# A change to a kernel

A Trainium2 kernel in raw Bass. Each change is traced through the code before it is run; then its result is given, and at the end why.

## The inputs

From the reference program:

~~~python
D_MODEL = 1024
BATCH = 1
SEQ = 512
DEPTH = 1
PLE_DIM = 256
NSA_HEADS = 8
NSA_KV_GROUPS = 2
NSA_REP = NSA_HEADS // NSA_KV_GROUPS
NSA_HEAD_DIM = 64
NSA_WIDTH = NSA_HEADS * NSA_HEAD_DIM
CMP_BLOCK = 32
CMP_STRIDE = 16
SEL_BLOCK = 64
N_SEL = 16
WINDOW = 512
SEL_Q_CHUNK = 16
MLA_HEADS = 8
Q_LORA = 256
KV_LORA = 128
QK_NOPE = 64
QK_ROPE = 32
V_DIM = 64
MLA_WIDTH = MLA_HEADS * V_DIM
ROPE_THETA = 10000.0
MAX_POS_OFFSET = 4096
D_FF = 2816
CONV_WIDTH = 3
Q_BLOCK = 128
EPS = 1e-6
NEG = -1e30
BIG = 1e9
IN_SIZES = (NSA_WIDTH, 6 * NSA_KV_GROUPS * NSA_HEAD_DIM, 3 * NSA_HEADS, Q_LORA, KV_LORA, QK_ROPE, 2 * D_MODEL)
N_IN = NSA_WIDTH + 6 * NSA_KV_GROUPS * NSA_HEAD_DIM + 3 * NSA_HEADS + Q_LORA + KV_LORA + QK_ROPE + 2 * D_MODEL
D_MIX = D_MODEL
HEAD_DIM = 64
D_HYENA = D_MIX // 2
D_FOURIER = D_MIX - D_HYENA
N_HYENA_HEADS = D_HYENA // HEAD_DIM
N_FOURIER_GROUPS = D_FOURIER // HEAD_DIM
N_MIX_HEADS = N_HYENA_HEADS + N_FOURIER_GROUPS
SHORT_CONV = 3
def setup_inputs(seed=0):
    out = dict(first_inputs(seed))
    for name, value in second_inputs(seed + 1).items():
        if name != "x":
            out[name + "_2"] = value
    return out
def setup_inputs(seed=0):
    import zlib
    import numpy as np
    out = dict(_drawn_inputs(seed))
    spreads = {}
    factors = {'nsa_pos_k': 5.247,
     'nsa_ck_b1': 8.0,
     'nsa_cv_b1': 3.381,
     'b_conv': 2.717,
     'norm1_g_2': 3.368,
     'conv_b_2': 3.219,
     'f_b_in_2': 4.641,
     'f_b_mid_2': 3.717,
     'f_freq_2': 5.31,
     'mix_g_2': 4.229,
     'norm2_g_2': 4.277,
     'b_group_2': 4.987,
     'b_router_2': 7.997,
     'final_g_2': 2.947}
    for name, (base, spread) in spreads.items():
        noise = np.random.default_rng([zlib.crc32(name.encode()), seed]).standard_normal(out[name].shape)
        drawn = base * np.exp(spread * noise) if base else spread * noise
        out[name] = jnp.asarray(drawn.astype(out[name].dtype))
    for name, factor in factors.items():
        out[name] = (out[name] * factor).astype(out[name].dtype)
    return out
~~~

## The kernel

This version passes the check below. Parts that the changes do not touch are left out, as marked.

~~~python
from contextlib import ExitStack
import numpy as np
import concourse.bass as bass
from concourse import mybir
F32 = mybir.dt.float32
F32R = mybir.dt.float32r
BF16 = mybir.dt.bfloat16
I32 = mybir.dt.int32
ALU = mybir.AluOpType
ACT = mybir.ActivationFunctionType
AX = mybir.AxisListType
P = 128
T = 512
NT = T // P
D = 1024
ND = D // P
EPS = 1e-6
NEG = -1e30
HEADS = 8
DH = 64
# ... lines 21 to 25 left out
N_EXP = 32
CH = 512
RING = 12
N_PAIR = N_EXP // 2
ROWS = P // 2
BLOCKS = T // ROWS
N_OVER = 2 * T // ROWS
CHUNK = 4 * 1024
# ... lines 34 to 48 left out
W_DFTK = W_TIME + 1
W_DFT = W_DFTK + 2
# ... lines 51 to 58 stand in the diff
HALF_ROOT = 0.5 ** 0.5
SIGNAL_ORDER = [0, 2, 1, 3]
PART_ORDER = [0, 2, 1, 3]
# ... lines 62 to 71 stand in the diff
SPLIT_TILES = [first + m for first, count, _ in SPLIT.values() for m in range(count)]
SPLIT_ROWS = [(name, k) for name in ("w_o", "down") for k in range(SPLIT[name][1])]
# ... lines 74 to 79 left out
for _n, _w in COLS:
    COL[_n] = (_at, _at + _w)
# ... lines 82 to 88 stand in the diff
    CST[_n] = (_at, _at + _w)
    _at += _w
# ... lines 91 to 93 left out
w_used w_high w_low rows_low hT_low nsa_hi nsa_lo mla_hi mla_lo mask_in at_rinv at_b at_r at_rc at_acc h_high h_back cols_in ident_in x_in0 x_in1 x_in2 x_in3 tab_in g_in decay_in out_st
dve_chain proj_fm_ev proj_mla_ev proj_v_ev cmp_blocks cmp_gelu cmp_kv cmp_ready mla_stat mla_func mla_norm mla_tr mla_tr_ev mla_up mla_dve mla_act q_rope shift_in qk_in cs_pe cs_act cs_dve at_s at_max at_exp at_tr at_ev_dve at_ev_act at_pv at_o mg_sig mg_ev up_conv up_dve
up_gelu up_g ple_mm ple_ev pg_mm pg_sig in2_lin in2_conv in2_f z_ready f_in flt_mm flt_act flt_dve
# ... lines 97 to 103 stand in the diff
def interleaved(post, norm):
    return [(post, 0), (post, 1), (norm, 0), (post, 2), (norm, 1), (post, 3), (norm, 2), (norm, 3)]
RMS = [("n1", i) for i in range(NT)] + interleaved("p1", "n2") + [("p2", i) for i in range(NT)] + interleaved("p3", "n3") \
    + [(n, i) for n in ("n4", "n5") for i in range(NT)]
TURNS = {}
_at = 0
for _n, _w in (("n1", 8), ("n2", 8), ("x2", 8), ("n3", 8), ("z", 4), ("x0", 4), ("y2", 8)):
    TURNS[_n] = (_at, _w)
    _at += _w
def build(nc, W, EX, x, cols, csts, cmp_tab, pos, grows, pT, fconst, fwout, decay, frow, out):
    ctx = ExitStack()
    with ctx:
# ... lines 116 to 123 left out
        S = {n: sem(n) for n in SEMS}
        landed = [sem(f"w_landed{s}") for s in range(RING)]
        chunk_in = [landed[0], landed[4], landed[8]] + [sem(f"chunk_in{c}") for c in range(3, 6)]
        pb = ctx.enter_context(nc.psum_tensor("banks", [P, 8, 512], F32))
        ring = sb("ring", [P, RING, 1024])
        X = sb("resid", [P, NT, D])
        hT_r, hT = two_views("hT", [P, ND, T])
        colt_r, colt = two_views("colt", [P, N_COLS])
        cst = sb("cst", [P, N_CST])
        grow = sb("grow", [P, D])
        junk = sb("junk", [P, 1024])
        st = sb("st", [P, 640])
        posi = sb("posi", [P, NT], I32)
        arena_r, arena = two_views("arena", [P, 27360])
        idx = sb("idx", [P, N_PAIR * BLOCKS], I32)
# ... lines 139 to 141 left out
        over = sb("over", [1, 3 * N_OVER], I32)
        at_in = [sb(f"at_in{q}", [P, 1], I32) for q in range(2)]
        at_tok, at_p = sb("at_tok", [P, 1]), sb("at_p", [P, 1])
        rows = nc.dram_tensor("rows", (T, D), F32).ap()
# ... lines 146 to 148 left out
        def cs(name):
            return cst[:, CST[name][0]:CST[name][1]]
        def ar(off, n):
            return arena[:, off:off + n]
        def ar3(off, a, b):
            return arena[:, off:off + a * b].rearrange("p (a b) -> p a b", a=a)
        ident = cs("ident")
# ... lines 156 to 201 left out
        spread = [ar(26336, 512)] * 11 + [junk[:, 0:512]]
# ... lines 203 to 210 left out
        def plain(ap):
            return ap.bitcast(F32)
        def ar_r(off, n):
            return arena_r[:, off:off + n]
# ... lines 215 to 236 left out
                act.wait_ge(S["w_used"], tile_n - 4)
# ... lines 238 to 247 left out
        def low_pool(pool, name, first=0, end=None):
# ... lines 249 to 253 left out
        def split_dve(dve, chain, name, src, first=0, end=None):
            for k in range(first, SPLIT[name][1] if end is None else end):
                n = SPLIT_ROWS.index((name, k))
                if n >= 2:
                    before, at = SPLIT_ROWS[n - 2]
# ... lines 259 to 262 left out
        def split_features(pe, name, m, bank, high, low, turn, first=0):
# ... lines 264 to 281 left out
        def split_tokens(pe, name, done, pairs, ready, high=None, low=None, order=None):
# ... lines 283 to 300 left out
            for q in range(2):
                ready(q)
                for k in range(2):
# ... lines 304 to 307 left out
                    if q == 1:
                        last.then_inc(S["w_used"], 1)
            for k in range(2, K - 2):
# ... lines 311 to 313 left out
                last.then_inc(S["w_used"], 1)
# ... lines 315 to 319 left out
                one(K - 1, i).then_inc(done, 1)
# ... lines 321 to 329 stand in the diff
        x0t = ar3(8192, NT, CH)
# ... lines 331 to 351 left out
        YB = ar3(10240, 4, CH)
# ... lines 353 to 375 stand in the diff
            if not spared(b, c):
                return chunk(c)[:, a:end]
            for place, first, last in PLACES[c]:
# ... lines 379 to 387 stand in the diff
        def y2_bank(b):
# ... lines 389 to 394 left out
        def tr_wait(eng, n):
            eng.wait_ge(S["copied_dve"], sum(TURNS[n]) // 2)
            eng.wait_ge(S["copied_act"], sum(TURNS[n]) // 2)
        def formed(eng, stage, j):
            before, count, first, tiles = BANKS[stage]
            if j == count - 1:
                eng.wait_ge(S["w_used"], first + tiles)
            else:
                eng.wait_ge(S["tf_mm"], before + j + 1)
        def signal(stage, j):
            before, count, first, tiles = BANKS[stage]
            return (S["w_used"], tiles) if j == count - 1 else (S["tf_mm"], 1)
        def opening(b):
            return isinstance(b, int) and b < 2
        def second_pool(pool):
# ... lines 410 to 415 left out
            pool.dma_start(ar(14336, 2048), decay).then_inc(S["decay_in"], 16)
# ... lines 417 to 438 left out
            for n, g in enumerate(SIGNAL_ORDER):
                pool.wait_ge(S["prod_ready"], n + 1)
                TT(YA[:, g, :], prod[n % 2][:, 0, :], prod[n % 2][:, 1, :], ALU.subtract)
                TT(YB[:, g, :], prod[n % 2][:, 2, :], prod[n % 2][:, 3, :], ALU.add).then_inc(S["y_ready"], 1)
# ... lines 443 to 470 stand in the diff
                with pool.Fori(0, N_OVER // 2) as turn:
                    for q in range(2):
                        valid = pool.value_load(over[0:1, bass.ds(turn * 2 + q, 1)], min_val=0, max_val=1)
# ... lines 474 to 507 stand in the diff
                        sp.wait_ge(done[c // 2], (b - 1 if spared(b - 1, c) else b) * (2 if c >= 4 else 1))
                        sp.dma_start(chunk(c), EX[b * 6 + c, :, :]).then_inc(chunk_in[c], 16)
            sp.wait_ge(S["over_ready"], 1)
            some = sp.value_load(over[0:1, 0:1], min_val=0, max_val=1)
            with sp.If(some > 0):
                with sp.Fori(0, N_OVER // 2) as turn:
                    for q in range(2):
                        valid = sp.value_load(over[0:1, bass.ds(turn * 2 + q, 1)], min_val=0, max_val=1)
                        with sp.If(valid > 0):
                            first = sp.value_load(over[0:1, bass.ds(turn * 2 + (q + 2 * N_OVER), 1)], min_val=0,
                                                  max_val=6 * (N_PAIR - 1))
                            for c in range(6):
                                if c >= 4:
                                    sp.wait_ge(done[2], turn * 4 + 2 * (N_PAIR + q))
                                else:
                                    sp.wait_ge(done[c // 2], turn * 2 + (N_PAIR + q))
                                sp.dma_start(chunk(c), EX[bass.ds(first + c, 1), :, :]).then_inc(chunk_in[c], 16)
# ... lines 525 to 528 left out
        def second_pe(pe):
            used = S["w_used"]
# ... lines 531 to 664 left out
            def out2(k, i):
                w, b = parts("out2", k), OUT2_ORDER[k]
                rows = (y2_high(b), out2_low[:, b, :])
# ... lines 668 to 691 left out
            for k in range(5):
                out2(k, 0).then_inc(S["w_used"], 1)
# ... lines 694 to 696 left out
            last.then_inc(S["w_used"], 1)
# ... lines 698 to 703 left out
            def logits(i):
# ... lines 705 to 711 stand in the diff
            out2_weights(7)
            for i in range(NT):
                last = out2(6, i)
                if i == NT - 1:
                    last.then_inc(S["w_used"], 1)
# ... lines 717 to 730 stand in the diff
            for i in range(NT):
# ... lines 732 to 734 left out
            for j in range(NT):
# ... lines 736 to 751 stand in the diff
                    pe.wait_ge(S["added"], (b - 2) * NT + 3)
                pe.wait_ge(S["x_ev_dve"], b + 1)
# ... lines 754 to 760 stand in the diff
                    if spared(b, v):
                        pe.wait_ge(S["spare_in"], 16 * sum(len(places) for places in PLACES))
                        continue
                    left = 1 if v in SPARE and (not isinstance(b, int) or b > SPARE[v]) else 0
                    pe.wait_ge(chunk_in[v], b * 16 + 16 * ((landings(4 * v) if v < 3 else 0) + 1 - left))
# ... lines 766 to 773 left out
            def turn_hidden(b):
                pe.wait_ge(S["ex_hid"], b + 1)
# ... lines 776 to 782 stand in the diff
                if not isinstance(b, int) or b >= 1:
                    pe.wait_ge(S["y_lo"], b * 2)
                if isinstance(b, int) and b >= 1:
# ... lines 786 to 800 left out
            def place(b, tiles):
                pe.wait_ge(S["spread"], b + 1)
# ... lines 803 to 806 left out
            def pair_pe(b):
# ... lines 808 to 812 left out
                if isinstance(b, int) and b >= 1:
# ... lines 814 to 825 stand in the diff
            pe.wait_ge(S["added"], (N_PAIR - 1) * NT)
            pe.wait_ge(S["spread"], N_PAIR)
            for h in range(2):
                pe.wait_ge(S["y_lo"], 2 * N_PAIR - 1 + h)
                for i in range(NT):
                    place_one(i, LAST[i][h], h)
            pe.wait_ge(S["over_ready"], 1)
            some = pe.value_load(over[0:1, 0:1], min_val=0, max_val=1)
            with pe.If(some > 0):
                with pe.Fori(0, N_OVER // 2) as turn:
# ... lines 836 to 842 stand in the diff
            tr_act(act, "n3", hT_r, ND, "norm1")
            for n in range(16):
# ... lines 845 to 847 left out
                act.wait_ge(S["w_used"], W_IN2 + n + 1)
# ... lines 849 to 927 left out
            nc.scalar.activation(RT[:, 288:304], RT[:, 272:288], ACT.Exp).then_inc(S["rt_exp"], 1)
            act.wait_ge(S["rt_g"], 2)
# ... lines 930 to 936 stand in the diff
                act.wait_ge(S["ex_gate"], b + 1)
                nc.scalar.activation(sil, pb[:, 0, :], ACT.Silu).then_inc(S["ex_sig"], 1)
            def hidden_act(b, p):
                act.wait_ge(S["h_tr"], b + 1)
                nc.scalar.activation(hbT[:, :, :], pb[:, 2, :].rearrange("p (k c) -> p k c", k=4), ACT.Copy).then_inc(S["h_ev"], 1)
# ... lines 942 to 953 stand in the diff
                square(act, "n5", i, X[:, i, :])
                root(act, "n5", i)
            act.wait_ge(S["over_ready"], 1)
            some = act.value_load(over[0:1, 0:1], min_val=0, max_val=1)
            with act.If(some > 0):
                with act.Fori(0, N_OVER // 2) as turn:
                    for q in range(2):
                        valid = act.value_load(over[0:1, bass.ds(turn * 2 + q, 1)], min_val=0, max_val=1)
                        with act.If(valid > 0):
                            act.wait_ge(S["at_out"], turn * 4 + (2 * q + 2))
# ... lines 964 to 967 left out
                for i in range(NT):
                    mean, rt, rstd = rms_columns("n5", i)
                    act.wait_ge(S["rms_ss"], len(RMS) + i)
                    nc.scalar.activation(junk[:, :], X[:, i, :], ACT.Square, scale=1.0 / D ** 0.5, accum_out=mean).then_inc(S["rms_ss"], 1)
                    act.wait_ge(S["rms_ss"], len(RMS) + i + 1)
                    nc.scalar.activation(rt, mean, ACT.Sqrt, bias=cs("eps")).then_inc(S["rms_rt"], 1)
        def second_dve(dve, chain):
            def L(ins):
                link(dve, chain, ins)
            TT, TS, STT = nc.vector.tensor_tensor, nc.vector.tensor_scalar, nc.vector.scalar_tensor_tensor
# ... lines 978 to 1131 left out
            def x_turned(i):
                dve.wait_ge(S["n4_tr"], 2 * i + 1)
                nc.vector.tensor_copy(xT[i][:, 0:4, :], pb[:, 2 * i, :].rearrange("p (k c) -> p k c", k=4)).then_inc(S["n4_ev_dve"], 1)
            def scale_n4(i):
# ... lines 1136 to 1143 stand in the diff
            x_turned(0)
# ... lines 1145 to 1149 left out
            x_turned(2)
# ... lines 1151 to 1157 stand in the diff
            TT(lg, lg, col("r_bias", 0, 36).unsqueeze(1).broadcast_to([P, NT, 36]), ALU.add).then_inc(S["rt_lg"], 1)
# ... lines 1159 to 1171 left out
            TT(by_t(272, 4), glog, gbest.unsqueeze(2).broadcast_to(b4), ALU.subtract).then_inc(S["rt_g"], 1)
# ... lines 1173 to 1184 left out
            TT(RT[:, 304:308], best2, best1, ALU.subtract).then_inc(S["rt_g"], 1)
# ... lines 1186 to 1190 left out
            dve.wait_ge(S["rank_mm"], 1)
# ... lines 1192 to 1194 left out
            rank, block, row, value, column = RT[:, 888:896], RT[:, 904:912], RT[:, 912:920], RT[:, 920:928], RT[:, 928:936]
            L(TS(block, rank, 1.0 / ROWS, 0.5 / ROWS - 0.5, ALU.mult, ALU.add))
            L(TS(block, block, ROUND, None, ALU.add))
            L(TS(block, block, ROUND, None, ALU.subtract))
# ... lines 1199 to 1213 stand in the diff
            L(TS(RT[:, 876:880], RT[:, 308:312], 1.0, None, ALU.add))
            L(TT(RT[:, 872:876], RT[:, 872:876], RT[:, 876:880], ALU.mult))
            L(nc.vector.reciprocal(RT[:, 880:884], RT[:, 872:876]))
            L(TT(RT[:, 884:888], RT[:, 880:884], RT[:, 308:312], ALU.mult))
# ... lines 1218 to 1238 stand in the diff
                    STT(out=y_low[:, h * 512:(h + 1) * 512], in0=pb[:, 3 + h, :], scalar=p, in1=plain(y_high[:, h * 512:(h + 1) * 512]),
                        op0=ALU.mult, op1=ALU.subtract).then_inc(S["y_lo"], 1)
            def add_pair(b, tiles, banks=PLACE):
                for i in tiles:
# ... lines 1243 to 1245 left out
                    first, second = banks[i]
                    half = X[:, i, :].rearrange("p (b c) -> p b c", b=2)
                    TT(half, half, pb[:, first:second + 1:second - first, :], ALU.add).then_inc(S["added"], 1)
# ... lines 1249 to 1256 stand in the diff
            for n in range(2, BLOCKS):
                L(STT(out=extra, in0=most, scalar=float(n * ROWS), in1=extra, op0=ALU.is_gt, op1=ALU.add))
            L(nc.vector.tensor_copy(incl, extra))
            for step in (1, 2, 4, 8):
                L(nc.vector.tensor_copy(alt, incl))
                L(TT(incl[:, step:N_PAIR], alt[:, step:N_PAIR], alt[:, 0:N_PAIR - step], ALU.add))
# ... lines 1263 to 1269 stand in the diff
            L(TT(res[:, 1, :], v, res[:, 1, :], ALU.subtract))
            L(TS(res[:, 3, :], res[:, 3, :], float(N_PAIR - 1), None, ALU.min))
            L(TS(res[:, 1, :], res[:, 1, :], 1.0, float(BLOCKS - 1), ALU.add, ALU.min))
# ... lines 1273 to 1286 stand in the diff
                rest_of_y(b, p_of[:, BLOCKS * b:BLOCKS * b + 1])
                if b == 0:
                    dve.wait_ge(S["over_ready"], 1)
                    some = dve.value_load(over[0:1, 0:1], min_val=0, max_val=1)
            add_pair(N_PAIR - 1, range(NT), LAST)
            with dve.If(some > 0):
                with dve.Fori(0, N_OVER // 2) as turn:
                    for q in range(2):
                        valid = dve.value_load(over[0:1, bass.ds(turn * 2 + q, 1)], min_val=0, max_val=1)
                        with dve.If(valid > 0):
                            b = turn * 2 + (N_PAIR + q)
                            pair_rows(b)
                            dve.wait_ge(S["at_out"], turn * 4 + (2 * q + 2))
                            spread_rows(at_tok[:, 0:1])
                            pair_hidden(b)
# ... lines 1302 to 1308 stand in the diff
            for i in range(NT):
                rstd = inverse_root(dve, chain, "n5", i)
                STT(out=X[:, i, :], in0=X[:, i, :], scalar=rstd, in1=grow[:, :], op0=ALU.mult, op1=ALU.mult).then_inc(S["fin_y"], 1)
# ... lines 1312 to 1317 left out
        def _(sp):
# ... lines 1319 to 1328 stand in the diff
                    sp.dma_start(qTm[at:at + 16, h, :], src[16 * h:16 * h + 16, :]).then_inc(S["qk_in"], 16)
            def k_rows(a, b):
                sp.dma_start(kTm[DH:QK, a:b, :], kTm[DH:QK, 4:5, :].broadcast_to([32, b - a, T])).then_inc(S["qk_in"], 16)
# ... lines 1332 to 1347 left out
            for n in range(W_MERGE + RING, 3 * RING):
                load(n)
# ... lines 1350 to 1359 stand in the diff
            pool.dma_start(cst[:, 0:P + 1], csts[:, 0:P + 1]).then_inc(S["ident_in"], 16)
# ... lines 1361 to 1365 left out
            pool.dma_start(grow[:, :], grows[0, :, :]).then_inc(S["g_in"], 16)
            low_pool(pool, "proj")
            pool.wait_ge(S["w_used"], W_CMP)
# ... lines 1369 to 1372 left out
            nc.gpsimd.tensor_tensor(q_first, q_first, crossed[0], ALU.subtract).then_inc(S["q_rope"], 1)
# ... lines 1374 to 1376 left out
            nc.gpsimd.tensor_copy(mask[:, T - P:T], cs("diag")).then_inc(S["mask_in"], 1)
            for w in range(len(GROUPS)):
# ... lines 1379 to 1383 left out
                nc.gpsimd.tensor_tensor(inverse[w % 2].rearrange("p (x c) -> p x c", c=DH),
                                        sums[:, w, :].unsqueeze(2).broadcast_to([P, HEADS, DH]),
                                        factor.unsqueeze(2).broadcast_to([P, HEADS, DH]), ALU.mult).then_inc(S["at_b"], 1)
# ... lines 1387 to 1409 left out
        def square(act, n, i, src):
            at = RMS.index((n, i))
# ... lines 1412 to 1463 left out
        def tr_split_dve(dve, n, high, low, done, B=ND, gain=None, bank0=0):
            half = TURNS[n][0] // 2
            for b in range(B):
                turned, g = pb[:, bank0 + b, :], col(gain, b) if gain else 1.0
# ... lines 1468 to 1482 left out
                eng.wait_ge(S["w_used"], last_tile + 1)
# ... lines 1484 to 1486 left out
        def _(pe):
            used = S["w_used"]
# ... lines 1489 to 1549 left out
            for i in range(NT):
                for pr in range(4):
                    for g in range(2):
                        r = slice(g * 64, g * 64 + 64)
                        at = i * P + pr * 32
# ... lines 1555 to 1895 left out
        def _(dve):
            chain = [0]
            def L(ins):
                link(dve, chain, ins)
# ... lines 1900 to 1904 left out
            link(dve, chain, nc.vector.tensor_copy(tri16[:, :], cs("tri")))
# ... lines 1906 to 1995 left out
            alibi = cs("alibi")
# ... lines 1997 to 2153 left out
    L(nc.vector.scalar_tensor_tensor(out=red, in0=turns, scalar=-TWO_PI_A, in1=ang, op0=ALU.mult, op1=ALU.add))
    L(nc.vector.scalar_tensor_tensor(out=red, in0=turns, scalar=-TWO_PI_B, in1=red, op0=ALU.mult, op1=ALU.add))
    L(nc.vector.scalar_tensor_tensor(out=red, in0=turns, scalar=-TWO_PI_C, in1=red, op0=ALU.mult, op1=ALU.add))
PI_LOW = 3.1415925025939941
def constants():
# ... lines 2159 to 2167 left out
    c["q_scale"] = np.repeat((DH ** -0.5 / slopes).reshape(2, 4), 64, axis=0)
    c["row_ok"] = (p >= 31)[:, None]
    c["giota"] = np.broadcast_to(np.arange(4), (P, 4))
# ... lines 2171 to 2178 stand in the diff
    tab = np.where(dist[:, :, None, :] >= 0, -dist[:, :, None, :] * np.ones((HEADS, 1)), NEG)
    return csts, tab.astype(f32).reshape(P, -1)
def transforms():
    f32 = np.float32
    p, f1, N = np.arange(P), np.arange(P), 2 * T
    alt = (-1.0) ** p
    def angles(f, n):
        return 2 * np.pi * (np.outer(p, f) % n) / n
    def row(*blocks):
        return np.concatenate(blocks, axis=1).astype(f32)
# ... lines 2189 to 2224 left out
def kernel(**a):
# ... lines 2226 to 2229 left out
    W = np.zeros((N_TILES, P, 1024), f32)
# ... lines 2231 to 2248 left out
        for half in range(2):
# ... lines 2250 to 2257 left out
    for m in range(ND):
        s = slice(m * P, m * P + P)
        at = [MERGE_ORDER.index((m, w)) for w in range(3)]
        put(by_rows(w_in[:, 1720:2744][:, s]), W_MERGE, at[0])
        put(by_rows(w_in[:, 2744:3768][:, s]), W_MERGE, at[1])
        both = [by_rows(a[name][0].reshape(HEADS, DH, D)[paired].reshape(-1, D)[:, s]) for name in ("w_br_nsa", "w_br_mla")]
        put(np.concatenate(both, axis=1), W_MERGE, at[2])
    for name, at in (("w_o", W_O), ("w_down", W_DOWN), ("w_ple", W_PLE), ("w_ple_gate", W_PGATE), ("w_out_2", W_OUT2)):
# ... lines 2266 to 2276 left out
    for at, tiles in transforms():
# ... lines 2278 to 2280 left out
    EX = np.empty((N_PAIR, 3, 2, P, CHUNK), f32)
# ... lines 2282 to 2316 left out
~~~

## The check

Each version is built for the chip and then run in the instruction-level simulator with its race detector on. The run must end, and the outputs must be finite and agree with the reference within bounds. A version can fail by a data race, a semaphore race, a deadlock, NaN or inf, wrong values, a read of memory that it has not written, or a refusal by the build. The simulator fills memory that was never written with NaN and refuses most reads of bytes that still belong to an earlier tile. The race detector takes semaphore waits and drains, with what follows from them, as order. Queue order serves between TensorE's matmuls and transposes, except in the row-tile case below; on another engine it does not order a compute instruction's write after an earlier compute instruction's read, whatever the distance. It also counts as data races, when nothing orders them, two engines on one PSUM bank and 32-partition quadrant, reads included; two matmuls from different row tiles of one tiling mode into one bank and quadrant; and two Pool instructions in which different Q7 cores both read or both write the same 16 partitions, the cores being counted from each operand's start partition. A wait on an engine's compute instruction covers its earlier compute instructions. Most reads of SBUF or PSUM bytes last written under another tensor's name are refused, padding included.

## Change 1, to the kernel above

~~~diff
--- before.py
+++ after.py
@@ -51,8 +51,8 @@
 W_IDFT = W_DFT + 2
 W_OUT2 = W_IDFT + 2
 W_ROUTE = W_OUT2 + 8
-W_EXP = W_ROUTE + 1
-N_TILES = W_EXP
+W_EXP = W_ROUTE
+N_TILES = W_ROUTE + 1
 MERGE_ORDER = [(0, 2), (1, 2), (0, 0), (0, 1), (1, 0), (1, 1)] + [(m, w) for m in range(2, 8) for w in range(3)]
 OUT2_ORDER = [4, 5, 6, 7, 0, 1, 2, 3]
 IN2_ORDER = [12, 13, 14, 15, 4, 5, 6, 7, 8, 9, 10, 11, 0, 1, 2, 3]
@@ -62,10 +62,12 @@
 Y2_ACT, Y2_DVE = 6, 2
 BANKS = {"channel": (0, 8, W_CHAN, 1), "time": (7, 4, W_TIME, 1), "filter": (10, 9, W_DFTK, 2), "signal": (18, 4, W_DFT, 2),
          "inverse": (21, 8, W_IDFT, 2)}
+def slot(n):
+    return (n - W_OUT2) % RING
 def landings(s):
-    return (W_EXP - s + RING - 1) // RING
+    return sum(slot(n) == s for n in range(W_EXP))
 def last_of_chunk(c):
-    return max(n for n in range(W_EXP - RING, W_EXP) if n % RING // 4 == c)
+    return max(n for n in range(W_EXP - RING, W_EXP) if slot(n) // 4 == c)
 SPLIT = {"proj": (W_PROJ_FM, W_CMP, 8192), "merge": (W_MERGE, 24, 17120), "w_o": (W_O, 8, 17120),
          "up": (W_UP, 2 * NF, 0), "down": (W_DOWN, NF, 0), "pgate": (W_PGATE, 8, 8192),
          "in2": (W_IN2, 16, 8192), "out2": (W_OUT2, 8, 20480)}
@@ -82,7 +84,7 @@
     _at += _w
 N_COLS = _at
 CSTS = [("ident", 128), ("eps", 1), ("ones", 128), ("diag", 128), ("alibi", 512), ("slopes", 8), ("q_scale", 4), ("inv_freq", 16), ("row_ok", 1),
-        ("giota", 4), ("eiota", 32), ("tri", 128), ("iota", 128), ("choice", 8), ("empty", 1)]
+        ("giota", 4), ("eiota", 32), ("tri", 128), ("iota", 128), ("choice", 8)]
 CST = {}
 _at = 0
 for _n, _w in CSTS:
@@ -97,7 +99,7 @@
 mixed tf_mm tf_act prod_ready y_ready xz_ready combined yh_dve pool_chain hn_sq_f hn_sq_h hn_ms hn_rt hn_y
 wo2_mm wo2_x n4_tr n4_ev_dve n4_ev_act rt_lg rt_g rt_exp rows_st xg_zero slot_ready sel_ready rank_mm counts_out
 over_ready x_tr x_ev_dve x_ev_act ex_gate ex_up ex_down ex_sig ex_hid h_tr h_ev y_hi y_lo spread p_ready placed added
-xg_in0 xg_in1 idx_in
+xg_in idx_in lg_done route_in
 spare_in at_in at_out gathers moe_x fin_y""".split()
 NORMS = ["n1", "n2", "n3", "n4", "n5"]
 POSTS = ["p1", "p2", "p3"]
@@ -321,9 +323,9 @@
             one(K - 2, NT - 1).then_inc(S["w_used"], 1)
             one(K - 1, NT - 1).then_inc(S["w_used"], 1)
         def tile(n):
-            return ring[:, n % RING, :]
+            return ring[:, slot(n), :]
         def arrived(pe, n):
-            pe.wait_ge(landed[n % RING], 16 * (n // RING + 1))
+            pe.wait_ge(landed[slot(n)], 16 * (n // RING + 1))
         uc = ar3(0, 12, T)
         uF = ar3(6144, 4, T)
         zt = ar3(4096, NT, CH)
@@ -353,23 +355,23 @@
         fws = ar(4096, 1024)
         fzs = ar(5120, 512)
         farg, fturn, fred, fh = [ar(512 * q, 512)[0:64, :] for q in range(4)]
-        Xg = ar3(20480, 2, D)
+        Xg = ar(20480, D)
         XT = ar3(22528, ND, P)
         hbT = ar3(23552, 4, P)
         y_high, y_low = [ar_r(off, D) for off in (24576, 25600)]
         sil = ar(26624, 512)
-        hb = ar(24064, 512)
+        router = st[:, 16:16 + 36 * ND]
         token_of, p_of = ar(27136, P), colt[:, 512:512 + P]
         spread_r = colt_r[:, 0:T]
-        token_row = cs("alibi")
         PLACE, LAST = [(2, 3), (4, 5), (6, 7), (0, 1)], [(0, 1), (3, 4), (5, 6), (2, 7)]
         def chunk(c):
             if c < 3:
                 return ring[:, 4 * c:4 * c + 4, :].rearrange("p s c -> p (s c)")
             return ar(8192 + CHUNK * (c - 3), CHUNK)
-        SPARE = {0: 4, 1: 8, 2: 12}
-        PLACES = [[(hT[:, :, :].rearrange("p k t -> p (k t)"), 0, CHUNK)], [(ar(0, CHUNK), 0, CHUNK)],
-                  [(ar(4096, 1536), 0, 1536), (ar(6656, 1536), 1536, 3072), (junk[:, :], 3072, CHUNK)]]
+        SPARE = {0: 3, 1: 6, 2: 9, 3: 12}
+        PLACES = [[(hT[:, :, :].rearrange("p k t -> p (k t)"), 0, CHUNK)], [(ar(4096, CHUNK), 0, CHUNK)], [(ar(0, CHUNK), 0, CHUNK)],
+                  [(junk[:, :], 0, 1024), (grow[:, :], 1024, 2048), (ar(21504, 1024), 2048, 3072), (ar(24064, 512), 3072, 3584),
+                   (cs("alibi"), 3584, CHUNK)]]
         def spared(b, c):
             return isinstance(b, int) and SPARE.get(c) == b
         def weights(b, c, a, end):
@@ -379,9 +381,11 @@
                 if first <= a and end <= last:
                     return place[:, a - first:end - first]
         fbias, rsum_b = grow[:, 0:512], grow[:, 512:1024]
-        RT = ar(5120, 2000)
-        slot_row, slot_value = ar3(24576, 2 * NT, P), ar3(25600, 2 * NT, P)
-        xT = [ar3(24576, ND, P), ar3(25600, ND, P)] + [hT[:, 2 * q:2 * q + 2, :].rearrange("p a (b c) -> p (a b) c", c=P) for q in range(2)]
+        RT = ar(22528, 1536)
+        slot_value = ar3(25600, 2 * NT, P)
+        slot_row_r, slot_value_r = [ar_r(off, 2 * NT * P).rearrange("p (j c) -> p j c", j=2 * NT) for off in (24576, 25600)]
+        FIRST = 2 * BLOCKS
+        xT = [ar3(off, ND, P) for off in (24576, 25600, 20480, 21504)]
         lg = RT[:, 0:144].rearrange("p (i c) -> p i c", i=NT)
         def y2_high(b):
             return ar_r(24576 + CH * (b - 4), CH) if b >= 4 else hT_r[:, b, :]
@@ -443,28 +447,32 @@
             pool.wait_ge(S["xz_ready"], 1)
             pool.dma_start(grow[:, :], grows[3, :, :]).then_inc(S["g_in"], 16)
             low_pool(pool, "out2", 2)
-            pool.wait_ge(S["norm_xn"], 4 * NT)
             for i in range(NT):
+                pool.wait_ge(S["norm_xn"], 3 * NT + i + 1)
                 pool.dma_start(rows[i * P:(i + 1) * P, :], xn[:, i, :]).then_inc(S["rows_st"], 16)
-            pool.dma_start(grow[:, :], grows[4, :, :]).then_inc(S["g_in"], 16)
-            pool.memset(ar(20480, 2048), 0.0).then_inc(S["xg_zero"], 1)
+            pool.wait_ge(S["lg_done"], 1)
+            pool.memset(Xg, 0.0).then_inc(S["xg_zero"], 1)
             pool.wait_ge(S["rows_st"], 16 * NT)
             pool.wait_ge(S["xg_zero"], 1)
+            pool.sem_inc(S["gathers"], 1)
             pool.wait_ge(S["idx_in"], 1)
-            def gather(b, q, at):
+            def gather(at):
+                pool.indirect_dma_start(out=Xg, out_offset=None, in_=rows,
+                                        in_offset=bass.IndirectOffsetOnAxis(ap=at, axis=0),
+                                        bounds_check=T - 1, oob_is_err=False).then_inc(S["xg_in"], 16)
+            def cleared(b):
+                pool.wait_ge(S["x_tr"], b * 2)
                 pool.sem_inc(S["gathers"], 1)
-                pool.indirect_dma_start(out=Xg[:, q, :], out_offset=None, in_=rows,
-                                        in_offset=bass.IndirectOffsetOnAxis(ap=at, axis=0),
-                                        bounds_check=T - 1, oob_is_err=False).then_inc(S[f"xg_in{q}"], 16)
-            def cleared(b, q):
-                pool.wait_ge(S["x_tr"], b * 2 + 2)
-                pool.sem_inc(S["gathers"], 1)
-                nc.gpsimd.memset(Xg[:, q, :], 0.0).then_inc(S["xg_zero"], 1)
-                pool.wait_ge(S["xg_zero"], b)
+                nc.gpsimd.memset(Xg, 0.0).then_inc(S["xg_zero"], 1)
+                pool.wait_ge(S["xg_zero"], b + 1)
             for b in range(N_PAIR):
-                if b >= 2:
-                    cleared(b, b % 2)
-                gather(b, b % 2, idx[:, BLOCKS * b:BLOCKS * b + 1])
+                if b >= 1:
+                    cleared(b)
+                if b == 2:
+                    pool.wait_ge(S["idx_in"], 2)
+                gather(idx[:, BLOCKS * b:BLOCKS * b + 1])
+            pool.wait_ge(S["ex_up"], SPARE[3] + 1)
+            pool.dma_start(grow[:, :], grows[4, :, :]).then_inc(S["g_in"], 16)
             pool.wait_ge(S["over_ready"], 1)
             some = pool.value_load(over[0:1, 0:1], min_val=0, max_val=1)
             with pool.If(some > 0):
@@ -474,34 +482,41 @@
                         with pool.If(valid > 0):
                             column = pool.value_load(over[0:1, bass.ds(turn * 2 + (q + N_OVER), 1)], min_val=0,
                                                      max_val=N_PAIR * BLOCKS - 1)
-                            cleared(turn * 2 + (N_PAIR + q), q)
+                            cleared(turn * 2 + (N_PAIR + q))
                             nc.gpsimd.tensor_copy(at_in[q][:, :], idx[:, bass.ds(column, 1)]).then_inc(S["at_in"], 1)
                             pool.wait_ge(S["at_in"], turn * 2 + (q + 1))
-                            gather(turn * 2 + (N_PAIR + q), q, at_in[q][:, 0:1])
+                            pool.sem_inc(S["gathers"], 1)
+                            gather(at_in[q][:, 0:1])
                             pool.wait_ge(S["y_lo"], turn * 4 + 2 * (N_PAIR + q))
                             nc.gpsimd.tensor_copy(at_tok[:, :], token_of[:, bass.ds(column, 1)]).then_inc(S["at_out"], 1)
                             nc.gpsimd.tensor_copy(at_p[:, :], p_of[:, bass.ds(column, 1)]).then_inc(S["at_out"], 1)
         def expert_stream(sp):
             done = [S["ex_gate"], S["ex_up"], S["ex_down"]]
-            sp.wait_ge(S["turned"], sum(TURNS["y2"]))
-            for c in range(3, 6):
-                if c == 5:
-                    sp.wait_ge(S["w_used"], W_OUT2 + 5)
-                sp.dma_start(chunk(c), EX[c, :, :]).then_inc(chunk_in[c], 16)
-            for c in sorted(range(3), key=last_of_chunk):
-                sp.wait_ge(S["w_used"], last_of_chunk(c) + 1)
+            def first_in(c):
                 sp.dma_start(chunk(c), EX[c, :, :]).then_inc(chunk_in[c], 16)
             def spare_in(c):
                 for place, first, end in PLACES[c]:
                     sp.dma_start(place, EX[6 * SPARE[c] + c, :, first:end]).then_inc(S["spare_in"], 16)
+            sp.wait_ge(S["w_used"], last_of_chunk(2) + 1)
+            first_in(2)
+            sp.wait_ge(S["turned"], sum(TURNS["y2"]))
+            sp.dma_start(router, W[W_ROUTE, :, 0:36 * ND]).then_inc(S["route_in"], 16)
+            first_in(3)
+            first_in(4)
+            sp.wait_ge(S["w_used"], last_of_chunk(0) + 1)
+            first_in(0)
+            sp.wait_ge(S["w_used"], W_OUT2 + 5)
+            first_in(5)
             sp.wait_ge(S["w_used"], W_EXP)
+            first_in(1)
             spare_in(0)
+            spare_in(1)
             sp.wait_ge(S["rows_st"], 16 * NT)
-            spare_in(1)
-            sp.wait_ge(S["counts_out"], 1)
-            sp.wait_ge(S["xg_in0"], 16)
-            sp.wait_ge(S["xg_in1"], 16)
             spare_in(2)
+            sp.wait_ge(S["lg_done"], 1)
+            sp.wait_ge(S["norm_xn"], 4 * NT)
+            sp.wait_ge(S["xg_in"], 16)
+            spare_in(3)
             for b in range(1, N_PAIR):
                 for c in range(6):
                     if not spared(b, c):
@@ -705,7 +720,7 @@
                 pe.wait_ge(S["n4_ev_dve"], i + 1)
                 pe.wait_ge(S["n4_ev_act"], i + 1)
                 for k in range(ND):
-                    last = nc.tensor.matmul(pb[:, 2 * i, 0:36], xT[i][:, k, :], tile(W_ROUTE)[:, 36 * k:36 * k + 36],
+                    last = nc.tensor.matmul(pb[:, 2 * i, 0:36], xT[i][:, k, :], router[:, 36 * k:36 * k + 36],
                                             start=(k == 0), stop=(k == ND - 1))
                 return last
             out2_weights(6)
@@ -717,14 +732,13 @@
                 out2(7, i).then_inc(*((S["wo2_mm"], 1) if i < NT - 1 else (S["w_used"], 1)))
                 if i in (1, 2):
                     turn_x(i - 1)
-            arrived(pe, W_ROUTE)
             pe.wait_ge(S["rt_lg"], 1)
             logits(0)
             turn_x(2)
             turn_x(3)
             for i in range(1, NT):
                 last = logits(i)
-            last.then_inc(used, 1)
+            last.then_inc(S["lg_done"], 1)
             pe.wait_ge(S["rt_lg"], 2)
             pe.wait_ge(S["rt_lg"], 1)
             pe.wait_ge(S["sel_ready"], 1)
@@ -736,16 +750,21 @@
                 last = nc.tensor.matmul(pb[:, 0, 0:32], ones16[:, :], sel[:, j, :], start=(j == 0), stop=(j == NT - 1))
             last.then_inc(S["rank_mm"], 1)
             for j in range(2 * NT):
-                pe.wait_ge(S["slot_ready"], j + 1)
-                last = nc.tensor.matmul(pb[:, 1, 0:P], slot_row[:, j, :], slot_value[:, j, :], start=(j == 0), stop=(j == 2 * NT - 1))
+                if j % NT == 0:
+                    pe.wait_ge(S["slot_ready"], 1 + j // NT)
+                last = nc.tensor.matmul(pb[:, 1, 0:FIRST], slot_row_r[:, j, :], slot_value_r[:, j, 0:FIRST], start=(j == 0), stop=(j == 2 * NT - 1))
             last.then_inc(S["rank_mm"], 1)
             for j in range(2 * NT):
-                pe.wait_ge(S["slot_ready"], 2 * NT + j + 1)
-                last = nc.tensor.matmul(pb[:, 2, 0:P], slot_row[:, j, :], slot_value[:, j, :], start=(j == 0), stop=(j == 2 * NT - 1))
+                pe.wait_ge(S["slot_ready"], 3 + j)
+                last = nc.tensor.matmul(pb[:, 2, 0:P], slot_row_r[:, j, :], slot_value_r[:, j, :], start=(j == 0), stop=(j == 2 * NT - 1))
             last.then_inc(S["rank_mm"], 1)
-            pe.sem_inc(S["x_tr"], 4)
-            def turn_rows(b, half, q):
-                pe.wait_ge(S[f"xg_in{q}"], half * 16 + 16)
+            def slot_weights():
+                for j in range(2 * NT):
+                    pe.wait_ge(S["slot_ready"], 3 + 2 * NT + j)
+                    last = nc.tensor.matmul(pb[:, 5, 0:P], plain(slot_row_r[:, j, :]), slot_value[:, j, :], start=(j == 0), stop=(j == 2 * NT - 1))
+                last.then_inc(S["rank_mm"], 1)
+            def turn_rows(b):
+                pe.wait_ge(S["xg_in"], b * 16 + 16)
                 if not isinstance(b, int):
                     pe.wait_ge(S["added"], b * NT)
                 elif b >= 2:
@@ -754,7 +773,7 @@
                 pe.wait_ge(S["x_ev_act"], b + 1)
                 for h in range(2):
                     for k in range(4):
-                        last = nc.tensor.transpose(pb[:, 6 + h, k * P:(k + 1) * P], Xg[:, q, (4 * h + k) * P:(4 * h + k + 1) * P], ident)
+                        last = nc.tensor.transpose(pb[:, 6 + h, k * P:(k + 1) * P], Xg[:, (4 * h + k) * P:(4 * h + k + 1) * P], ident)
                     last.then_inc(S["x_tr"], 1)
             def both_in(b, c):
                 for v in (c, c + 1):
@@ -776,7 +795,7 @@
                 if isinstance(b, int) and b >= 1:
                     pe.wait_ge(S["added"], (b - 1) * NT + 1)
                 for k in range(4):
-                    last = nc.tensor.transpose(pb[:, 2, k * P:(k + 1) * P], hb[:, k * P:(k + 1) * P], ident)
+                    last = nc.tensor.transpose(pb[:, 2, k * P:(k + 1) * P], sil[:, k * P:(k + 1) * P], ident)
                 last.then_inc(S["h_tr"], 1)
             def down(b):
                 pe.wait_ge(S["h_ev"], b + 1)
@@ -814,12 +833,14 @@
                     place(b - 1, (0, 1, 2))
                 product(b, 2, 1, S["ex_up"])
                 if isinstance(b, int) and b + 1 < N_PAIR:
-                    turn_rows(b + 1, (b + 1) // 2, (b + 1) % 2)
+                    turn_rows(b + 1)
+                if isinstance(b, int) and b == 0:
+                    slot_weights()
                 turn_hidden(b)
                 if isinstance(b, int) and b >= 1:
                     place(b - 1, (3,))
                 down(b)
-            turn_rows(0, 0, 0)
+            turn_rows(0)
             pe.wait_ge(S["counts_out"], 1)
             for b in range(N_PAIR):
                 pair_pe(b)
@@ -836,7 +857,7 @@
                     for q in range(2):
                         valid = pe.value_load(over[0:1, bass.ds(turn * 2 + q, 1)], min_val=0, max_val=1)
                         with pe.If(valid > 0):
-                            turn_rows(turn * 2 + (N_PAIR + q), turn + N_PAIR // 2, q)
+                            turn_rows(turn * 2 + (N_PAIR + q))
                             pair_pe(turn * 2 + (N_PAIR + q))
                             place(turn * 2 + (N_PAIR + q), range(NT))
         def second_act(act):
@@ -930,7 +951,7 @@
             nc.scalar.activation(RT[:, 308:312], RT[:, 304:308], ACT.Exp).then_inc(S["rt_exp"], 1)
             act.sem_inc(S["x_ev_act"], 1)
             def rows_act(b):
-                act.wait_ge(S["x_tr"], b * 2 + 6)
+                act.wait_ge(S["x_tr"], b * 2 + 2)
                 nc.scalar.activation(XT[:, 4:8, :], pb[:, 7, :].rearrange("p (k c) -> p k c", k=4), ACT.Copy)\
                     .then_inc(S["x_ev_act"], 1)
             def gate_act(b):
@@ -942,12 +963,14 @@
                 for h in range(2):
                     act.wait_ge(S["ex_down"], b * 2 + h + 1)
                     nc.scalar.activation(y_high[:, h * 512:(h + 1) * 512], pb[:, 3 + h, :], ACT.Copy, scale=p).then_inc(S["y_hi"], 1)
+            act.wait_ge(S["counts_out"], 1)
             rows_act(0)
-            act.wait_ge(S["p_ready"], 1)
             for b in range(N_PAIR):
                 gate_act(b)
                 if b + 1 < N_PAIR:
                     rows_act(b + 1)
+                if b == 0:
+                    act.wait_ge(S["p_ready"], 1)
                 hidden_act(b, p_of[:, BLOCKS * b:BLOCKS * b + 1])
             for i in range(NT):
                 act.wait_ge(S["added"], NT * (N_PAIR - 1) + i + 1)
@@ -1136,8 +1159,8 @@
                 dve.wait_ge(S["wo2_x"], i + 1)
                 dve.wait_ge(S["g_in"], 64)
                 norm_scale(dve, chain, "n4", i, grow)
-            w36 = tile(W_ROUTE)[:, 0:36 * ND].rearrange("p (k c) -> p k c", c=36)
-            arrived(dve, W_ROUTE)
+            w36 = router.rearrange("p (k c) -> p k c", c=36)
+            dve.wait_ge(S["route_in"], 16)
             TT(w36, w36, col("norm2", 0, ND).unsqueeze(2).broadcast_to([P, ND, 36]), ALU.mult).then_inc(S["rt_lg"], 1)
             add_out2(0)
             add_out2(1)
@@ -1151,7 +1174,7 @@
             x_turned(3)
             scale_n4(2)
             scale_n4(3)
-            dve.wait_ge(S["w_used"], W_EXP)
+            dve.wait_ge(S["lg_done"], 1)
             b4 = [P, NT, 4]
             rstd = st[:, 8:12]
             L(TT(lg, pb[:, 0:8:2, 0:36], rstd.unsqueeze(2).broadcast_to([P, NT, 36]), ALU.mult))
@@ -1199,15 +1222,24 @@
             L(STT(out=row, in0=block, scalar=-float(ROWS), in1=rank, op0=ALU.mult, op1=ALU.add))
             L(TT(row, row, second, ALU.add))
             L(STT(out=column, in0=pairs, scalar=float(BLOCKS), in1=block, op0=ALU.mult, op1=ALU.add))
-            L(TT(value, cs("choice"), row, ALU.subtract))
-            TT(slot_row[:, :, :], cs("iota").unsqueeze(1).broadcast_to([P, 2 * NT, P]), row.unsqueeze(2).broadcast_to([P, 2 * NT, P]),
-               ALU.is_equal)
+            def hot_row(first, end):
+                return TT(slot_row_r[:, first:end, :], cs("iota").unsqueeze(1).broadcast_to([P, end - first, P]),
+                          row[:, first:end].unsqueeze(2).broadcast_to([P, end - first, P]), ALU.is_equal)
+            early = slot_value[:, :, 0:FIRST]
+            L(TT(early, cs("iota")[:, 0:FIRST].unsqueeze(1).broadcast_to([P, 2 * NT, FIRST]),
+                 column.unsqueeze(2).broadcast_to([P, 2 * NT, FIRST]), ALU.is_equal))
+            L(TT(slot_value_r[:, :, 0:FIRST], early, cs("choice").unsqueeze(2).broadcast_to([P, 2 * NT, FIRST]), ALU.mult))
+            for first in (0, NT):
+                hot_row(first, first + NT).then_inc(S["slot_ready"], 1)
+            dve.wait_ge(S["rank_mm"], 2)
+            L(TS(token_of[:, 0:FIRST], pb[:, 1, 0:FIRST], float(T), None, ALU.add))
+            nc.vector.tensor_copy(idx[:, 0:FIRST], token_of[:, 0:FIRST]).then_inc(S["idx_in"], 1)
             for j in range(2 * NT):
-                TS(slot_value[:, j, :], cs("iota"), column[:, j:j + 1], value[:, j:j + 1], ALU.is_equal, ALU.mult)\
+                TS(slot_value_r[:, j, :], cs("iota"), column[:, j:j + 1], cs("choice")[:, j:j + 1], ALU.is_equal, ALU.mult)\
                     .then_inc(S["slot_ready"], 1)
-            dve.wait_ge(S["rank_mm"], 2)
-            L(TS(token_of, pb[:, 1, 0:P], cs("empty"), None, ALU.add))
-            nc.vector.tensor_copy(idx[:, :], token_of).then_inc(S["idx_in"], 1)
+            dve.wait_ge(S["rank_mm"], 3)
+            L(TS(token_of[:, FIRST:P], pb[:, 2, FIRST:P], float(T), None, ALU.add))
+            nc.vector.tensor_copy(idx[:, FIRST:P], token_of[:, FIRST:P]).then_inc(S["idx_in"], 1)
             dve.sem_inc(S["x_ev_dve"], 1)
             dve.wait_ge(S["rt_exp"], 2)
             L(nc.vector.tensor_reduce(RT[:, 872:876], by_t(288, 4), AX.X, ALU.add))
@@ -1218,21 +1250,19 @@
             for j in range(2 * NT):
                 TS(slot_value[:, j, :], cs("iota"), column[:, j:j + 1], RT[:, 880 + j:881 + j], ALU.is_equal, ALU.mult)\
                     .then_inc(S["slot_ready"], 1)
-            for i in range(NT):
-                L(TS(token_row[:, i * P:(i + 1) * P], cs("iota"), float(P * i), None, ALU.add))
-            counts = RT[0:1, 1400:1432]
+            counts = RT[0:1, 1480:1512]
             nc.vector.tensor_copy(counts, pb[0:1, 0, 0:32]).then_inc(S["counts_out"], 1)
-            dve.wait_ge(S["rank_mm"], 3)
-            nc.vector.tensor_copy(p_of, pb[:, 2, 0:P]).then_inc(S["p_ready"], 1)
             def pair_rows(b):
-                dve.wait_ge(S["x_tr"], b * 2 + 5)
+                dve.wait_ge(S["x_tr"], b * 2 + 1)
                 nc.vector.tensor_copy(XT[:, 0:4, :], pb[:, 6, :].rearrange("p (k c) -> p k c", k=4)).then_inc(S["x_ev_dve"], 1)
             def spread_rows(tokens):
-                TS(spread_r, token_row, tokens, None, ALU.is_equal).then_inc(S["spread"], 1)
+                for i in range(NT):
+                    last = TS(spread_r[:, i * P:(i + 1) * P], cs("iota"), float(P * i), tokens, ALU.add, ALU.is_equal)
+                last.then_inc(S["spread"], 1)
             def pair_hidden(b):
                 dve.wait_ge(S["ex_up"], b + 1)
                 dve.wait_ge(S["ex_sig"], b + 1)
-                TT(hb, sil, pb[:, 1, :], ALU.mult).then_inc(S["ex_hid"], 1)
+                TT(sil, sil, pb[:, 1, :], ALU.mult).then_inc(S["ex_hid"], 1)
             def rest_of_y(b, p):
                 for h in range(2):
                     dve.wait_ge(S["y_hi"], b * 2 + h + 1)
@@ -1249,8 +1279,8 @@
             pair_rows(0)
             dve.wait_ge(S["counts_out"], 1)
             o1 = RT[0:1, :]
-            most, extra, incl, alt = o1[:, 944:960], o1[:, 960:976], o1[:, 976:992], o1[:, 992:1008]
-            both = o1[:, 1008:1008 + N_OVER * N_PAIR]
+            most, extra, incl, alt = o1[:, 1024:1040], o1[:, 1040:1056], o1[:, 1056:1072], o1[:, 1072:1088]
+            both = o1[:, 1088:1088 + N_OVER * N_PAIR]
             by_pair = counts.rearrange("p (b e) -> p b e", e=2)
             L(TT(most, by_pair[:, :, 0], by_pair[:, :, 1], ALU.max))
             L(TS(extra, most, float(ROWS), None, ALU.is_gt))
@@ -1263,7 +1293,7 @@
             v = cs("eiota")[0:1, 0:N_OVER]
             both3 = both.rearrange("p (v e) -> p v e", e=N_PAIR)
             L(TT(both3, incl.unsqueeze(1).broadcast_to([1, N_OVER, N_PAIR]), v.unsqueeze(2).broadcast_to([1, N_OVER, N_PAIR]), ALU.is_le))
-            res = o1[:, 1272:1272 + 4 * N_OVER].rearrange("p (k v) -> p k v", k=4)
+            res = o1[:, 1352:1352 + 4 * N_OVER].rearrange("p (k v) -> p k v", k=4)
             L(nc.vector.tensor_reduce(res[:, 3, :], both3, AX.X, ALU.add))
             L(TT(both3, both3, extra.unsqueeze(1).broadcast_to([1, N_OVER, N_PAIR]), ALU.mult))
             L(nc.vector.tensor_reduce(res[:, 1, :], both3, AX.X, ALU.add))
@@ -1273,14 +1303,17 @@
             L(STT(out=res[:, 1, :], in0=res[:, 3, :], scalar=float(BLOCKS), in1=res[:, 1, :], op0=ALU.mult, op1=ALU.add))
             L(TS(res[:, 2, :], res[:, 3, :], 6.0, None, ALU.mult))
             L(TS(res[:, 0, :], v, incl[:, N_PAIR - 1:N_PAIR], None, ALU.is_lt))
-            L(nc.vector.tensor_copy(over[:, :], o1[:, 1272:1272 + 3 * N_OVER]))
-            nc.vector.tensor_copy(o1[:, 1272:1273], o1[:, 1273:1274]).then_inc(S["over_ready"], 1)
+            L(nc.vector.tensor_copy(over[:, :], o1[:, 1352:1352 + 3 * N_OVER]))
+            nc.vector.tensor_copy(o1[:, 1352:1353], o1[:, 1353:1354]).then_inc(S["over_ready"], 1)
             for b in range(N_PAIR):
                 if b:
                     add_pair(b - 1, (0, 1, 2))
                 pair_hidden(b)
                 if b + 1 < N_PAIR:
                     pair_rows(b + 1)
+                if b == 0:
+                    dve.wait_ge(S["rank_mm"], 4)
+                    nc.vector.tensor_copy(p_of, pb[:, 5, 0:P]).then_inc(S["p_ready"], 1)
                 if b:
                     add_pair(b - 1, (3,))
                 spread_rows(token_of[:, BLOCKS * b:BLOCKS * b + 1])
@@ -1302,7 +1335,7 @@
                             rest_of_y(b, at_p[:, 0:1])
                             add_pair(b, range(NT))
                             dve.wait_ge(S["added"], b * NT + NT)
-                            nc.vector.tensor_copy(o1[:, 1272:1273], o1[:, 1273:1274])
+                            nc.vector.tensor_copy(o1[:, 1352:1353], o1[:, 1353:1354])
                 dve.sem_inc(S["moe_x"], 1)
                 dve.wait_ge(S["rms_rt"], len(RMS) + NT)
             dve.wait_ge(S["g_in"], 80)
@@ -1319,10 +1352,10 @@
             for s in range(RING):
                 if s < 2:
                     sp.wait_ge(S[f"x_in{1 + 2 * s}"], 16)
-                sp.dma_start(ring[:, s, :], W[s, :, :]).then_inc(landed[s], 16)
+                sp.dma_start(ring[:, slot(s), :], W[s, :, :]).then_inc(landed[slot(s)], 16)
             def load(n):
                 sp.wait_ge(S["w_used"], n + 1 - RING)
-                sp.dma_start(ring[:, n % RING, :], W[n, :, :]).then_inc(landed[n % RING], 16)
+                sp.dma_start(ring[:, slot(n), :], W[n, :, :]).then_inc(landed[slot(n)], 16)
             def q_rows(h):
                 for part, src in enumerate((q_first, q_second)):
                     at = DH + 16 * part
@@ -1350,10 +1383,10 @@
             with sp.Fori(3, W_EXP // RING) as turn:
                 for s in range(RING):
                     sp.wait_ge(S["w_used"], turn * RING + (s + 1 - RING))
-                    sp.dma_start(ring[:, s, :], W[turn * RING + s, :, :]).then_inc(landed[s], 16)
+                    sp.dma_start(ring[:, slot(s), :], W[turn * RING + s, :, :]).then_inc(landed[slot(s)], 16)
             for n in range(W_EXP // RING * RING, W_EXP):
                 sp.wait_ge(S["w_used"], n + 1 - RING)
-                sp.dma_start(ring[:, n % RING, :], W[n, :, :]).then_inc(landed[n % RING], 16)
+                sp.dma_start(ring[:, slot(n), :], W[n, :, :]).then_inc(landed[slot(n)], 16)
             expert_stream(sp)
         @block.gpsimd
         def _(pool):
@@ -2171,8 +2204,7 @@
     c["eiota"] = np.broadcast_to(np.arange(32), (P, 32))
     c["tri"] = p[:, None] < p[None, :]
     c["iota"] = np.broadcast_to(p, (P, P))
-    c["choice"] = p[:, None] + P * (np.arange(2 * NT) % NT)[None, :] - 2 * T
-    c["empty"] = 2 * T + p[:, None]
+    c["choice"] = p[:, None] + P * (np.arange(2 * NT) % NT)[None, :] - T
     csts = np.concatenate([c[n].astype(f32) for n, _ in CSTS], axis=1)
     t = np.arange(T).reshape(NT, P).T
     dist = t[:, :, None] - (np.arange(N_CMP) * 16 + 31)[None, None, :]
~~~

### Trace

1. The hunks, in order.
 - Constants: `W_EXP = W_ROUTE`, `slot(n) = (n - W_OUT2) % RING`, `landings`, `last_of_chunk`. Constant `empty` goes. Semaphores `xg_in`, `lg_done`, `route_in` are new.
 - Layout: `Xg` one buffer at 20480; `hb` goes; `router` in `st` 16:304; `SPARE`/`PLACES` get a fourth entry; `RT` at 22528 (1536 wide); `xT[2]`, `xT[3]` at 20480 and 21504; F32R slot views.
 - Pool: per-tile stores, one-buffer gathers, late `grow` load.
 - SP: `expert_stream` order.
 - PE: router logits, 16-column first rank product, `slot_weights` in bank 5, `x_tr` without its offset.
 - ACT: waits on `counts_out`, then `p_ready` later.
 - DVE: early/late slots, in-place `sil`, four-part spread, scratch moved by 80.
 - Loaders use `slot`. Host: `choice` is token − T.

2. Ring. `W_ROUTE = W_OUT2 + 8`, so tiles W_OUT2..W_OUT2+7 take slots 0..7 and W_OUT2−4..W_OUT2−1 take 8..11. Any aligned dozen visits every slot once, so tile n is landing `n // RING + 1` of its slot, which is what `arrived` waits for. The `Fori` writes tile turn*12+s to `slot(s)`, the same slot. `last_of_chunk`: chunk 2 gives W_OUT2−1, chunk 0 gives W_OUT2+3, chunk 1 gives W_EXP−1. `first_in` waits for `w_used` past each. `w_used` ends at W_EXP because `out2(7, 3)` increments it and the router no longer does.

3. Router. SP loads `W[W_ROUTE, :, 0:288]` into `st` 16:304, and `N_TILES` still includes that tile. DVE waits `route_in` 16, scales in place and increments `rt_lg`; PE waits `rt_lg` 1 before `logits(0)`. Does `st` 16:304 hold live statistics? `rstd = st[:, 8:12]` ends at 12, and the load follows the full `turned` count of y2. The definition of `rms_columns` and the head-norm columns are left out, so this stays a small risk.

4. `xT[2]` and `xT[3]` lie on the out2 split-weight base 20480. `turn_x(2)` and `turn_x(3)` are issued after `out2(7, i)`, and `x_turned(2)` waits `n4_tr` 5, a PE increment after them. The Trainium skill's TensorE page says matmuls complete in program order. The weight reads are over. Pool's memset of `Xg` waits `lg_done`, after `logits(3)`, so `xT[2]` is dead too.

5. Spares. `PLACES` has 1+1+1+5 = 8 pieces; PE waits 128. hT and 4096:8192 load after `w_used` W_EXP, 0:4096 after `rows_st` 64. The fourth loads junk, grow, 21504:22528, 24064:24576 and alibi after `lg_done`, `norm_xn` 16 and `xg_in` 16. `grow` was last read by the n4 scaling, which `norm_xn` covers. Its pieces total 1024*3+512*2 = 4096, with edges at multiples of 512; one product slice cannot exceed a 512-column bank, and the former split at 1536 already required 512 slices. For b = 4, c = 0, SP waits `ex_gate` 3, the last use of the ring copy (pair 2). For c = 3, b = 13, it waits `ex_up` 12. PE's `left` is 1 beyond 12. All counts agree.

6. Does the late `grow` load overwrite expert weights? Pool waits `ex_up` 13, so pair 12's up product is done, and PE had waited `spare_in` 128. DVE waits `g_in` 80 before n5. Pool reaches this after gather 15, which needs `x_tr` 30 from `turn_rows(14)`, in pair 13. No cycle.

7. Gathers. Initial memset makes `xg_zero` 1. `cleared(1)` waits `x_tr` 2, given by `turn_rows(0)`; then `xg_zero` 2. `cleared(15)` waits 30 and 16. An overflow pair 16 waits `x_tr` 32 and `xg_zero` 17; total `x_tr` after 16 pairs is 32. `turn_rows(b)` waits 16b+16, and gather b+1 cannot start before PE has met that wait, so increments of two gathers never mix. `rows_act(b)` waits 2b+2, `pair_rows(b)` 2b+1. Columns 0 and 8 of `idx` lie in the first `FIRST = 16`; b = 2 reads column 16 after `idx_in` 2. Fewer `gathers` increments matter to no printed wait.

8. Slots. DVE increments `slot_ready` 1, 2 (hot rows), 3..10 (late values), 11..18 (weights). PE waits 1 at j = 0, 2 at j = 4, then 3+j, then 11+j. Value rewrites follow `rank_mm` 2 and 3, so PE reads are finished. The F32R operands are 0/1 and integers −512..−1, at most nine significant bits before trailing zeros. If F32R kept only bf16's 8 bits token indices would break, but the kernel treats F32R as a high part with a low correction. The width is not given by the Trainium skill; a residual risk. Adding T restores tokens; an empty row yields 512, above `bounds_check` 511 and matching no spread column (0..511).

9. RT at 22528:24064 now lies under `XT` (22528:23552) and `hbT` (23552:24064). Could XT be written while DVE still needs RT? ACT's `rows_act(0)` waits `counts_out` 1, a DVE increment after every use of columns below 1024; `pair_rows(0)` is on DVE itself, after `L`-linked work. Overflow scratch uses 1024..1416 and counts 1480:1512, all within hbT. `hidden_act(0)` needs `h_tr`, hence `ex_hid`, issued after `over_ready`; the wait covers those DVE reads. In the overflow loop the copy at 1352 touches hbT after `added` b*NT+NT, when `down(b)` is over, and the next hbT write depends on a later `ex_hid`.

10. In-place `sil`. Might ACT's next Silu overwrite it before PE transposes it? `gate_act(b+1)` waits `ex_gate` b+2, incremented by PE after `turn_hidden(b)`. DVE's write waits `ex_sig`; PE's read waits `ex_hid`. Ordered.

11. Bank 5. `slot_weights` writes it during pair 0; DVE reads it after `rank_mm` 4. `place(0)` waits `spread` 1, incremented after the p_of copy on DVE. `slot_row` and `slot_value` share bytes with `y_high` and `y_low`; ACT writes y_high after `ex_down` 1, which PE signals after `slot_weights`. ACT needs `p_ready` after `rows_act(1)`; DVE gives it after `pair_rows(1)`; PE has issued both `turn_rows(1)` and `slot_weights` before waiting `ex_hid` 1. No cycle. Banks 0, 1, 2 of the rank stage are all read before `counts_out`, which PE waits for before pair 0.

12. Spread. Each `TS` takes an immediate and a `[P, 1]` scalar, legal on VectorE. The last one's increment covers the others. The `spread_r` rewrite follows `add_pair(b - 1, (3,))`, hence PE's last placement read. In-place `early` to `slot_value_r` is elementwise and linked.

13. Weighing. No printed line yields a fault: counts, lifetimes and bank orders close. The riskiest new access is XT over RT, closed by `act.wait_ge(S["counts_out"], 1)` and, on DVE, by the `L`-linked work before `pair_rows(0)`. What remains open is hidden: the other users of `st` 16:304 and of 4096:8192, and the F32R width for nine-bit integers. The forecast is a pass.

Verdict before the run: it passes the check (chance of passing: 77 in 100).

### Result

The version passed the check. It also gave the right result on a Trainium2 chip.

## Why change 1 passed

A near version read memory that it had not written, or went out of bounds:

~~~text
RuntimeError: Attempt to read data for sbuf tensor arena (id: 18) accessed memory that's potentially conflicting with
  - arena_r (line 123, 
~~~

From that version to this one:

~~~diff
--- before.py
+++ after.py
@@ -383,5 +383,5 @@
         fbias, rsum_b = grow[:, 0:512], grow[:, 512:1024]
         RT = ar(22528, 1536)
-        slot_row, slot_value = ar3(24576, 2 * NT, P), ar3(25600, 2 * NT, P)
+        slot_value = ar3(25600, 2 * NT, P)
         slot_row_r, slot_value_r = [ar_r(off, 2 * NT * P).rearrange("p (j c) -> p j c", j=2 * NT) for off in (24576, 25600)]
         FIRST = 2 * BLOCKS
@@ -472,4 +472,6 @@
                     pool.wait_ge(S["idx_in"], 2)
                 gather(idx[:, BLOCKS * b:BLOCKS * b + 1])
+            pool.wait_ge(S["ex_up"], SPARE[3] + 1)
+            pool.dma_start(grow[:, :], grows[4, :, :]).then_inc(S["g_in"], 16)
             pool.wait_ge(S["over_ready"], 1)
             some = pool.value_load(over[0:1, 0:1], min_val=0, max_val=1)
@@ -521,6 +523,4 @@
                         sp.wait_ge(done[c // 2], (b - 1 if spared(b - 1, c) else b) * (2 if c >= 4 else 1))
                         sp.dma_start(chunk(c), EX[b * 6 + c, :, :]).then_inc(chunk_in[c], 16)
-            sp.wait_ge(S["ex_up"], SPARE[3] + 1)
-            sp.dma_start(grow[:, :], grows[4, :, :]).then_inc(S["g_in"], 16)
             sp.wait_ge(S["over_ready"], 1)
             some = sp.value_load(over[0:1, 0:1], min_val=0, max_val=1)
@@ -762,5 +762,5 @@
                 for j in range(2 * NT):
                     pe.wait_ge(S["slot_ready"], 3 + 2 * NT + j)
-                    last = nc.tensor.matmul(pb[:, 5, 0:P], slot_row[:, j, :], slot_value[:, j, :], start=(j == 0), stop=(j == 2 * NT - 1))
+                    last = nc.tensor.matmul(pb[:, 5, 0:P], plain(slot_row_r[:, j, :]), slot_value[:, j, :], start=(j == 0), stop=(j == 2 * NT - 1))
                 last.then_inc(S["rank_mm"], 1)
             def turn_rows(b):
~~~

The version passes. The easiest place to break was `slot_weights`, which must read one-hot rows under the name that wrote them. `hot_row` writes them through `slot_row_r`, a view of `arena_r`. The kept line is `plain(slot_row_r[:, j, :])`: `plain` only does `ap.bitcast(F32)`, so the read stays on `arena_r`. The right operand `slot_value[:, j, :]` is read from `arena`, and its last writer before `slot_ready` 11..18 is the `TS(slot_value[:, j, :], ...)` loop, also on `arena`.

The near version passed `slot_row[:, j, :]`, an `ar3(24576, ...)` view of `arena`, although nothing in the changed code writes the rows under that name. Its message names a read of `arena` conflicting with `arena_r`. Of the lines that differ, only this operand (and the `slot_row` definition) fits; moving the `grow` load changes no arena access. The rule, from the stated check, is that most reads of bytes last written under another tensor's name are refused. On a chip both names are the same bytes, so the near version would likely compute the same; not run.

The lifetimes also close: ACT's first `XT` write waits for `counts_out`, and `y_high` waits for `ex_down`, after `slot_weights`.

The trace in hindsight. The forecast was right. Steps 9 and 11 closed the real lifetime risks, XT and hbT over RT and y_high over the slot rows. The gap is that steps 8 and 11 followed `slot_ready`, `rank_mm` and bank 5 but never compared the tensor name of the one-hot rows' writer with `plain(slot_row_r[:, j, :])`, the very place where the near version failed. Step 3 (other users of `st` 16:304), step 5 (the product slices) and step 8 (F32R width) rested on left-out lines or an unstated width. The simulator and chip results leave no sign of trouble there on these inputs: the nine-bit token integers came through the F32R product well enough for correct output.

To carry over. When a change makes a buffer written through an F32R alias and keeps one plain F32 reader, check for every read which tensor name last wrote the bytes; a bitcast of the written alias keeps the name, a second view of the twin tensor does not.
